# A change to a kernel

A Trainium2 kernel in Tile. Each change is traced through the code before it is run; then its result is given, and at the end why.

## The inputs

From the reference program:

~~~python
D_MODEL = 2048
BATCH = 1
SEQ = 256
DEPTH = 1
N_ATT_HEADS = 8
HEAD_DIM = 128
ATT_WIDTH = N_ATT_HEADS * HEAD_DIM
MOBA_BLOCK = 256
MOBA_TOPK = 3
Q_CHUNK = 128
N_SGU_GROUPS = 8
SGU_GROUP_DIM = 128
SGU_WIDTH = N_SGU_GROUPS * SGU_GROUP_DIM
SGU_CHUNK = 128
IN_SPLITS = (ATT_WIDTH, ATT_WIDTH, ATT_WIDTH, ATT_WIDTH,
             SGU_WIDTH, SGU_WIDTH, SGU_WIDTH,
             D_MODEL, D_MODEL)
IN_WIDTH = 4 * ATT_WIDTH + 3 * SGU_WIDTH + 2 * D_MODEL
EPS = 1e-6
NEG_INF = -1e30
kernel_name = "hybrid_moba_gmlp_gated_layer"
_drawn_inputs = setup_inputs
def setup_inputs(seed: int = 0) -> dict:
    key = jax.random.key(seed)
    ks = jax.random.split(key, 12)
    f32 = jnp.float32
    x = jax.random.normal(ks[0], (BATCH, SEQ, D_MODEL), f32)
    norm_g = 1.0 + 0.02 * jax.random.normal(ks[1], (DEPTH, D_MODEL), f32)
    w_in = jax.random.normal(ks[2], (DEPTH, D_MODEL, IN_WIDTH), f32) * D_MODEL ** -0.5
    q_norm_g = 1.0 + 0.02 * jax.random.normal(ks[3], (DEPTH, HEAD_DIM), f32)
    k_norm_g = 1.0 + 0.02 * jax.random.normal(ks[4], (DEPTH, HEAD_DIM), f32)
    sgu_norm_g = 1.0 + 0.02 * jax.random.normal(ks[5], (DEPTH, SGU_GROUP_DIM), f32)
    w_spatial = jax.random.normal(ks[6], (DEPTH, N_SGU_GROUPS, SGU_CHUNK, SGU_CHUNK), f32) * SGU_CHUNK ** -0.5
    b_spatial = 1.0 + 0.1 * jax.random.normal(ks[7], (DEPTH, N_SGU_GROUPS, SGU_CHUNK), f32)
    w_proj_a = jax.random.normal(ks[8], (DEPTH, ATT_WIDTH, D_MODEL), f32) * ATT_WIDTH ** -0.5
    w_proj_b = jax.random.normal(ks[9], (DEPTH, SGU_WIDTH, D_MODEL), f32) * SGU_WIDTH ** -0.5
    w_out = jax.random.normal(ks[10], (DEPTH, D_MODEL, D_MODEL), f32) * D_MODEL ** -0.5
    return {"x": x, "norm_g": norm_g, "w_in": w_in, "q_norm_g": q_norm_g,
            "k_norm_g": k_norm_g, "sgu_norm_g": sgu_norm_g, "w_spatial": w_spatial,
            "b_spatial": b_spatial, "w_proj_a": w_proj_a, "w_proj_b": w_proj_b,
            "w_out": w_out}
def setup_inputs(seed=0):
    import zlib
    import numpy as np
    out = dict(_drawn_inputs(seed))
    spreads = {}
    factors = {'norm_g': 6.342, 'q_norm_g': 8.0, 'k_norm_g': 8.0, 'sgu_norm_g': 8.0, 'b_spatial': 2.845}
    for name, (base, spread) in spreads.items():
        noise = np.random.default_rng([zlib.crc32(name.encode()), seed]).standard_normal(out[name].shape)
        drawn = base * np.exp(spread * noise) if base else spread * noise
        out[name] = __import__('jax').numpy.asarray(drawn.astype(out[name].dtype))
    for name, factor in factors.items():
        out[name] = (out[name] * factor).astype(out[name].dtype)
    return out
~~~

## The kernel

This version passes the check below.

~~~python
import inspect
from contextlib import ExitStack
import numpy as np
import concourse.bacc as bacc
import concourse.bass as bass
import concourse.tile as tile
from concourse import mybir
from concourse.bass_utils import run_bass_kernel_spmd
from concourse.masks import make_identity
from concourse._compat import with_exitstack
F32 = mybir.dt.float32
F32R = mybir.dt.float32r
BF16 = mybir.dt.bfloat16
U8 = mybir.dt.uint8
AF = mybir.ActivationFunctionType
ALU = mybir.AluOpType
AX = mybir.AxisListType
P = 128
S = 256
D = 2048
KT = D // P
H = 8
EPS = 1e-6
NEG_INF = -1e30
ATT_SCALE = P ** -0.5
WORDS = 2048
B = 512
COLS = {"q": 0, "k": 1024, "v": 2048, "za": 3072, "ub": 4096, "vb": 5120, "zb": 6144,
        "ga": 7168, "gb": 9216}
SK = (0, 1, 2, 3)
MIXED = (4, 5, 0, 1, 6, 2, 3, 7)
LATE = (5, 6, 0, 1, 2, 3, 4, 7)
GATE = (5, 0, 1, 6, 2, 3, 4, 7)
OUT = ((0, 1, 2, 4, 3, 5, 6, 7), (4, 0, 1, 5, 2, 3, 6, 7))
PLAIN = (0, 1, 2, 3, 4, 5, 6, 7)
GATE6 = (6, 0, 1, 2, 3, 4, 5, 7)
ORDER = {"vb": (4, 5, 6, 0, 1, 2, 3, 7)}
FIVE = ("g",)
SIX = ()
SCRATCH = ("vb", "ub", "zb", "g", "out")
NVEC = KT + 2 + H
def sevens(name, c):
    return SK + (4, 5)[:2 if name == "g" and c in SIX else name in FIVE]
def schedule():
    s = []
    def quad(name, c, order):
        s.extend(("quad", name, c, kp, n) for n, kp in enumerate(order))
    quad("q", 0, PLAIN)
    for name in ("k", "v", "za", "vb", "ub", "zb"):
        quad(name, 0, ORDER.get(name, MIXED))
    for c in range(4):
        quad("g", c, GATE6 if c in SIX else GATE)
        s.extend(("proj", "proj", c, q, q) for q in range(4))
    for c in range(2):
        quad("out", c, OUT[c])
    return s
@with_exitstack
def hybrid_layer_kernel(
    ctx: ExitStack,
    tc: tile.TileContext,
    w: bass.AP,
    xT: bass.AP,
    x: bass.AP,
    wsT: bass.AP,
    sg: bass.AP,
    out: bass.AP,
):
    nc = tc.nc
    G = schedule()
    NG = len(G)
    const = ctx.enter_context(tc.tile_pool(name="const", bufs=1))
    big = ctx.enter_context(tc.tile_pool(name="big", bufs=10))
    unit = ctx.enter_context(tc.tile_pool(name="unit", bufs=10))
    wpool = ctx.enter_context(tc.tile_pool(name="wpool", bufs=6))
    small = ctx.enter_context(tc.tile_pool(name="small", bufs=4))
    psum = ctx.enter_context(tc.tile_pool(name="psum", bufs=1, space=bass.MemoryType.PSUM))
    dram = ctx.enter_context(tc.tile_pool(name="dram", bufs=1, space=bass.MemoryType.DRAM))
    def slot(dtype, name):
        return big.tile([P, WORDS], dtype, tag="big", name=name)
    def u(name, dtype=F32):
        return unit.tile([P, B], dtype, tag="u", name=name)
    def bank(b, name):
        return psum.tile([P, B], F32, tag=f"b{b}", name=name)
    def f(ap):
        return ap.bitcast(F32)
    engines = (mybir.EngineType.SP, mybir.EngineType.Pool, mybir.EngineType.Activation, mybir.EngineType.DVE,
               mybir.EngineType.PE)
    ctx.enter_context(tc.manual_schedule(engines=set(engines)))
    raw, wh, wl, th, tl = {}, {}, {}, {}, {}
    pre = {}
    ring = [dram.tile([P, B], F32, tag=f"ring{n}", name=f"ring{n}") for n in range(10)]
    def strassen(i):
        if i >= NG or G[i][0] != "quad" or G[i][1] == G[0][1]:
            return False
        return G[i][3] in sevens(*G[i][1:3])
    def load_piece(i, a, b):
        nc.sync.dma_start(raw[i][:, a:b], w[i, :, a:b])
    def new_raw(i):
        raw[i] = wpool.tile([P, WORDS], F32, tag="raw", bufs=4, name=f"raw{i}")
    def pre_copy(i):
        if i < NG and strassen(i) and G[i][1] in SCRATCH:
            pre[i] = ring[len(pre) % len(ring)]
            nc.sync.dma_start(pre[i], w[i, :, 0:B])
    def pre_sum(i):
        if i in pre:
            nc.gpsimd.dma_start(pre[i], w[i, :, B:2 * B], accum_op=ALU.add)
    def load(i, pieces=1):
        if i >= NG:
            return
        new_raw(i)
        if i in pre:
            nc.sync.dma_start(raw[i][:, 0:B], pre[i])
            load_piece(i, B, WORDS)
            return
        n = WORDS // pieces
        for a in range(pieces):
            load_piece(i, a * n, (a + 1) * n)
    def halve(h, l, r):
        nc.scalar.copy(h, r)
        nc.vector.tensor_tensor(l, r, f(h), op=ALU.subtract)
    def split(i, pieces=1, js=None, mid=(), late=()):
        def run(hook):
            for fn, a in hook:
                fn(*a)
        if i >= NG:
            run(mid)
            run(late)
            return
        r = raw[i]
        if not strassen(i):
            if i not in wh:
                wh[i] = wpool.tile([P, WORDS], F32R, tag="wh", bufs=3, name=f"wh{i}")
                wl[i] = wpool.tile([P, WORDS], F32R, tag="wl", bufs=3, name=f"wl{i}")
            n = WORDS // pieces
            for j in js or range(pieces):
                sl = slice(j * n, (j + 1) * n)
                halve(wh[i][:, sl], wl[i][:, sl], r[:, sl])
            run(mid)
            run(late)
            return
        t = wpool.tile([P, 3 * B], F32, tag="t", bufs=1, name=f"t{i}")
        wh[i] = wpool.tile([P, WORDS], F32R, tag="wh", bufs=3, name=f"wh{i}")
        wl[i] = wpool.tile([P, WORDS], F32R, tag="wl", bufs=3, name=f"wl{i}")
        th[i] = wpool.tile([P, 3 * B], F32R, tag="th", bufs=3, name=f"th{i}")
        tl[i] = wpool.tile([P, 3 * B], F32R, tag="tl", bufs=2, name=f"tl{i}")
        T1, T2, T3 = (t[:, a * B:(a + 1) * B] for a in range(3))
        if i in pre:
            nc.scalar.copy(wh[i], r)
            run(mid)
        else:
            nc.scalar.copy(wh[i][:, B:], r[:, B:])
            run(mid)
            nc.vector.tensor_tensor(r[:, 0:B], r[:, 0:B], r[:, B:2 * B], op=ALU.add)
            nc.scalar.copy(wh[i][:, 0:B], r[:, 0:B])
        nc.vector.tensor_tensor(T2, r[:, 0:B], r[:, 2 * B:3 * B], op=ALU.add)
        nc.vector.tensor_tensor(T1, T2, r[:, B:2 * B], op=ALU.subtract)
        nc.vector.tensor_tensor(T3, T2, r[:, 3 * B:], op=ALU.add)
        nc.scalar.copy(th[i], t)
        run(late)
        nc.vector.tensor_tensor(wl[i], r, f(wh[i]), op=ALU.subtract)
        nc.vector.tensor_tensor(tl[i], t, f(th[i]), op=ALU.subtract)
    X = {}
    def heads(ap):
        return ap.rearrange("p (h d) -> p h d", d=P)
    xv = u("xv")
    vec0 = xv[:, 0:NVEC]
    vec = const.tile([P, NVEC], F32, name="vec")
    xt = [slot(F32, f"xt{i}").rearrange("p (k t) -> p k t", t=S) for i in range(2)]
    xh, xl = [], []
    def load_x(p0, p1):
        nc.sync.dma_start(xt[p0 // 8][:, p0 % 8:(p1 - 1) % 8 + 1, :],
                          xT[:, NVEC + p0 * S:NVEC + p1 * S].rearrange("p (k t) -> p k t", t=S))
    new_raw(0)
    nc.sync.dma_start(xv[:, 0:NVEC + S], xT[:, 0:NVEC + S])
    load_piece(0, 0, B)
    load_piece(0, B, 2 * B)
    load_x(1, 2)
    load_piece(0, 2 * B, WORDS)
    load_x(2, 4)
    load(1, pieces=2)
    load_x(4, 8)
    load(2, pieces=2)
    load_x(8, 10)
    load(3, pieces=2)
    load_x(10, 12)
    load_x(12, 16)
    xn = [slot(F32, f"xnat{m}") for m in range(2)]
    def load_nat():
        for m in range(2):
            nc.sync.dma_start(xn[m], x[m * P:(m + 1) * P, :])
    for i in range(2):
        xh.append(slot(F32R, f"xuh{i}").rearrange("p (k t) -> p k t", t=S))
        xl.append(slot(F32R, f"xul{i}").rearrange("p (k t) -> p k t", t=S))
    warm = unit.tile([P, B], BF16, tag="u", name="warm")
    nc.vector.memset(warm, 0.0)
    ps_w = bank(0, "ps_w")
    for _ in range(8):
        nc.tensor.matmul(ps_w, warm[:, 0:P], warm, start=True, stop=True)
    def split_x(kp, js=None):
        i, a = kp // 4, 2 * (kp % 4)
        for j in js or range(2):
            src = xv[:, NVEC:NVEC + S] if kp + j == 0 else xt[i][:, a + j, :]
            nc.scalar.activation(xt[i][:, a + j, :], src, AF.Copy, scale=vec0[:, 2 * kp + j:2 * kp + j + 1])
        sl = slice(a + js[0], a + js[0] + 1) if js else slice(a, a + 2)
        src = xt[i][:, sl, :]
        nc.scalar.copy(xh[i][:, sl, :], src)
        nc.vector.tensor_tensor(xl[i][:, sl, :], src, f(xh[i][:, sl, :]), op=ALU.subtract)
    ident = const.tile([P, P], F32, name="ident")
    make_identity(nc, ident)
    mhalf = const.tile([P, 8], F32, name="mhalf")
    nc.gpsimd.memset(mhalf[:, 0:4], -0.5)
    ninf = mhalf[:, 4:5]
    nc.gpsimd.memset(ninf, NEG_INF)
    tri_f = u("tri_f").rearrange("p (h t) -> p h t", t=P)
    nc.gpsimd.memset(tri_f, 1.0)
    nc.gpsimd.affine_select(out=tri_f, in_=tri_f, pattern=[[0, 4], [1, P]], base=0,
                            channel_multiplier=-1, compare_op=ALU.is_gt, fill=0.0)
    tri = const.tile([P, 4, P], U8, name="tri")
    nc.gpsimd.tensor_copy(tri, tri_f)
    gain = const.tile([P, P], F32, name="gain")
    def load_mix():
        X["ws"] = [u(f"ws{c}") for c in range(2)]
        for c in range(2):
            t = heads(X["ws"][c])
            nc.sync.dma_start(t, wsT[:, 4 * c:4 * c + 4, :])
        nc.sync.dma_start(gain, bass.AP(tensor=sg.tensor, offset=sg.offset, ap=[[0, P], [1, P]]))
    def causal_mix():
        for c in range(2):
            t = heads(X["ws"][c])
            nc.gpsimd.affine_select(out=t, in_=t, pattern=[[0, 4], [1, P]], base=0,
                                    channel_multiplier=-1, compare_op=ALU.is_ge, fill=0.0)
    rstd = const.tile([P, 2], F32, name="rstd")
    ssum = const.tile([P, 2], F32, name="ssum")
    def rsqrt(dst, src, n, count):
        ms = small.tile([P, 8], F32, tag="ms", name="ms")
        nc.vector.tensor_scalar(ms[:, :n], src, 1.0 / count, EPS, op0=ALU.mult, op1=ALU.add)
        nc.gpsimd.tensor_tensor(dst, ms[:, :n], mhalf[:, :n], op=ALU.pow)
    def stats():
        for m in range(2):
            nc.scalar.activation(xn[m], xn[m], AF.Square, accum_out=ssum[:, m:m + 1])
        rsqrt(rstd, ssum, 2, D)
    def spare(t):
        return t.rearrange("p (k h) t -> p k h t", h=2)[:, :, 0, P:]
    def forms_4():
        Fs = u("F4").rearrange("p (a k t) -> p a k t", a=4, t=P)
        four_forms(Fs, xt[1][:, 0:2, :])
        X["F4"] = Fs[:, :, 0]
    F5h, F5l = (const.tile([P, B], F32R, name=n).rearrange("p (a k t) -> p a k t", a=4, t=P) for n in ("F5h", "F5l"))
    def forms_5():
        Fs = u("F5").rearrange("p (a k t) -> p a k t", a=4, t=P)
        four_forms(Fs, xt[1][:, 2:4, :])
        nc.scalar.copy(F5h, Fs)
        nc.vector.tensor_tensor(F5l, Fs, f(F5h), op=ALU.subtract)
    def halves_4():
        nc.scalar.copy(spare(xh[0]), X["F4"])
        nc.vector.tensor_tensor(spare(xl[0]), X["F4"], f(spare(xh[0])), op=ALU.subtract)
    def forms(src, name):
        src = xt[0] if src == "x" else X[src, 0]
        Fs = slot(F32, f"F{name}").rearrange("p (a k t) -> p a k t", a=4, t=P)
        four_forms(Fs, src)
        X["F", name] = Fs
    def four_forms(Fs, src):
        X4 = src.rearrange("p (k h) t -> p k h t", h=2)
        a11, a12, a21, a22 = X4[:, :, 0, 0:P], X4[:, :, 1, 0:P], X4[:, :, 0, P:], X4[:, :, 1, P:]
        F = [Fs[:, a] for a in range(4)]
        nc.vector.tensor_tensor(F[0], a22, a21, op=ALU.subtract)
        nc.vector.scalar_tensor_tensor(F[1], F[0], -1.0, a11, op0=ALU.mult, op1=ALU.subtract)
        nc.vector.tensor_tensor(F[2], a11, a21, op=ALU.subtract)
        nc.vector.tensor_tensor(F[3], a12, F[1], op=ALU.add)
    def halves_h(name):
        Fh = X["Fh", name] = slot(F32R, f"Fh{name}").rearrange("p (a k t) -> p a k t", a=4, t=P)
        nc.scalar.copy(Fh, X["F", name])
    def halves_l(name):
        Fl = X["Fl", name] = slot(F32R, f"Fl{name}").rearrange("p (a k t) -> p a k t", a=4, t=P)
        nc.vector.tensor_tensor(Fl, X["F", name], f(X["Fh", name]), op=ALU.subtract)
    def three(acc, hi, lo, bh, bl, start, stop, first=False):
        order = ((lo, bh), (hi, bh), (hi, bl))
        if first:
            order = ((hi, bh), (lo, bh), (hi, bl))
        for n, (a, b) in enumerate(order):
            nc.tensor.matmul(acc, a, b, start=(start and n == 0), stop=(stop and n == 2))
    BLK = {"12": 0, "11": 1, "22": 2, "21": 3}
    def direct(L, hs, ls, i, kp, start, stop):
        t, a = kp // 4, 2 * (kp % 4)
        order = [(c, kh) for c in range(4) for kh in range(2)]
        if i == 0:
            order = [(c, kh) for kh in range(2) for col in (1, 0) for c in (col, 2 + col)]
        for c, kh in order:
            r, col = c // 2, c % 2
            hi = hs[t][:, a + kh, r * P:(r + 1) * P]
            lo = ls[t][:, a + kh, r * P:(r + 1) * P]
            o = BLK[f"{kh + 1}{col + 1}"] * B
            three(L[c], hi, lo, wh[i][:, o:o + B], wl[i][:, o:o + B], start[c == 3] and kh == 0, stop and kh == 1,
                  first=(i == 0))
    def seven(E, L, i, kp, first, last, started, hs, ls, Fh, Fl):
        a = 2 * (kp % 4)
        def A(kh, r):
            return hs[kp // 4][:, a + kh, r * P:(r + 1) * P], ls[kp // 4][:, a + kh, r * P:(r + 1) * P]
        def Fm(n):
            if G[i][1] != "out" and kp == 4:
                return spare(hs[0])[:, n], spare(ls[0])[:, n]
            if G[i][1] != "out" and kp == 5:
                return F5h[:, n, 0], F5l[:, n, 0]
            return Fh[:, n, kp % 4, :], Fl[:, n, kp % 4, :]
        def W(b):
            o = BLK[b] * B
            return wh[i][:, o:o + B], wl[i][:, o:o + B]
        def T(n):
            if n == 0:
                return W("12")
            return th[i][:, (n - 1) * B:n * B], tl[i][:, (n - 1) * B:n * B]
        for acc, (hi, lo), (bh, bl) in ((L[0], A(1, 0), W("21")), (L[1], Fm(3), W("22")), (E[0], A(0, 0), W("11")),
                                       (E[3], Fm(0), T(0)), (E[2], Fm(2), T(1)), (E[1], Fm(1), T(2)),
                                       (L[2], A(1, 1), T(3))):
            three(acc, hi, lo, bh, bl, first if any(acc is e for e in E) else not started, last and any(acc is e for e in E))
    def early(E, name, res=None):
        c11, h, c22, c12 = (u(f"{name}_{n}") for n in ("c11", "h", "c22", "c12"))
        nc.scalar.copy(c11, E[0])
        nc.vector.tensor_tensor(h, E[1], c11, op=ALU.add)
        nc.vector.tensor_tensor(c12, E[3], h, op=ALU.add)
        nc.vector.tensor_tensor(h, E[2], h, op=ALU.add)
        nc.vector.tensor_tensor(c22, E[3], h, op=ALU.add)
        if res:
            for t, r, op in ((c11, res[0], ALU.add), (c12, res[1], ALU.subtract), (h, res[2], ALU.add),
                             (c22, res[3], ALU.subtract)):
                nc.vector.tensor_tensor(t, t, r, op=op)
        return c11, c12, h, c22
    def final_one(L, e, j, sl=slice(0, B)):
        nc.vector.tensor_tensor(e[j][:, sl], L[j][:, sl], e[j][:, sl], op=ALU.subtract if j % 2 else ALU.add)
    def final(L, e):
        for j in range(4):
            final_one(L, e, j)
        c11, c12, h, c22 = e
        return [[c11, c12], [h, c22]]
    QUARTERS = ((0, 0), (1, 0), (0, 1), (1, 1))
    def squares(name, n):
        m, c = QUARTERS[n]
        C = X[name][m][c]
        ss = X["ss", name, n] = small.tile([P, 4], F32, tag="ss", bufs=8, name="ss")
        junk = u("junk")
        scale = rstd[:, m:m + 1] if name == "k" else 1.0
        for h in range(4):
            nc.scalar.activation(junk[:, h * P:(h + 1) * P], C[:, h * P:(h + 1) * P], AF.Square,
                                 scale=scale, accum_out=ss[:, h:h + 1])
    def root(name, n):
        X["rs", name, n] = small.tile([P, 4], F32, tag="rs", bufs=8, name="rs")
        rsqrt(X["rs", name, n], X["ss", name, n], 4, P)
    def norm(name, n):
        m, c = QUARTERS[n]
        C = X[name][m][c]
        rs = X["rs", name, n]
        if name == "k":
            nc.scalar.activation(rs, rs, AF.Copy, scale=rstd[:, m:m + 1])
        for h in range(4):
            sl = C[:, h * P:(h + 1) * P]
            nc.scalar.activation(sl, sl, AF.Copy, scale=rs[:, h:h + 1])
        if name == "vb":
            t = heads(C)
            nc.vector.tensor_tensor(t, t, gain[:, None, :].to_broadcast([P, 4, P]), op=ALU.mult)
    def func(name, fn):
        for m in range(2):
            for c in range(2):
                nc.scalar.activation(X[name][m][c], X[name][m][c], fn, scale=rstd[:, m:m + 1])
    def transpose4(b, src, name):
        ps = bank(b, name)
        for h in range(4):
            nc.tensor.transpose(ps[:, h * P:(h + 1) * P], src[:, h * P:(h + 1) * P], ident)
        return ps.rearrange("p (h t) -> p h t", t=P)
    def turn_qk(name, banks):
        dst = X[name + "T"] = slot(F32, name + "T").rearrange("p (h t) -> p h t", t=S)
        col = KT + (0 if name == "q" else 1)
        ps = [transpose4(banks[n], X[name][m][c], f"ps_{name}T{m}{c}") for n, (m, c) in enumerate(QUARTERS)]
        yield
        for (m, c), ps in zip(QUARTERS, ps):
            nc.scalar.activation(dst[:, 4 * c:4 * c + 4, m * P:(m + 1) * P], ps, AF.Copy, scale=vec[:, col:col + 1])
    def score(banks):
        X["S1"] = slot(F32, "S1").rearrange("p (h t) -> p h t", t=S)
        for hg in range(2):
            X["S0", hg] = u(f"S0{hg}").rearrange("p (h t) -> p h t", t=P)
        qT, kT = X["qT"], X["kT"]
        n = 0
        for hg in range(2):
            for c, b in ((0, 0), (1, 0), (1, 1)):
                ps = bank(banks[n % 4], f"ps_s{c}{hg}{b}")
                n += 1
                for h in range(4):
                    nc.tensor.matmul(ps[:, h * P:(h + 1) * P], qT[:, 4 * hg + h, c * P:(c + 1) * P],
                                     kT[:, 4 * hg + h, b * P:(b + 1) * P], start=True, stop=True)
                pv = ps.rearrange("p (h t) -> p h t", t=P)
                dst = X["S0", hg] if c == 0 else X["S1"][:, 4 * hg:4 * hg + 4, b * P:(b + 1) * P]
                nc.scalar.copy(dst, pv)
                if b == c:
                    nc.vector.copy_predicated(dst, tri, ninf[:, None, :].to_broadcast([P, 4, P]))
    def scores(hg, c):
        return X["S0", hg] if c == 0 else X["S1"][:, 4 * hg:4 * hg + 4, :]
    def soft_max(hg):
        for c in range(2):
            mx = small.tile([P, 4], F32, tag="mx", name="mx")
            nc.vector.reduce_max(mx, scores(hg, c), axis=AX.X)
            nm = X["nm", c, hg] = small.tile([P, 4], F32, tag="nm", name="nm")
            nc.vector.tensor_scalar_mul(nm, mx, -ATT_SCALE)
    def soft_exp(hg):
        for c in range(2):
            s = scores(hg, c)
            sm = X["sm", c, hg] = small.tile([P, 4], F32, tag="sm", name="sm")
            for h in range(4):
                nc.scalar.activation(s[:, h, :], s[:, h, :], AF.Exp, bias=X["nm", c, hg][:, h:h + 1],
                                     scale=ATT_SCALE, accum_out=sm[:, h:h + 1])
    def soft_sum(hg):
        for c in range(2):
            rc = X["rc", c, hg] = small.tile([P, 4], F32, tag="rc", bufs=4, name="rc")
            nc.vector.reciprocal(rc, X["sm", c, hg])
    def turn_p(hg, banks):
        pt = X["PT", hg] = slot(F32, f"PT{hg}")[:, 0:12 * P].rearrange("p (n h t) -> p n h t", n=3, t=P)
        PS = []
        for n, (c, b) in enumerate(((0, 0), (1, 0), (1, 1))):
            s = scores(hg, c)
            PS.append(bank(banks[n], f"ps_p{hg}{n}"))
            for h in range(4):
                nc.tensor.transpose(PS[n][:, h * P:(h + 1) * P], s[:, h, b * P:(b + 1) * P], ident)
        yield
        for n, (c, b) in enumerate(((0, 0), (1, 0), (1, 1))):
            ps = PS[n]
            nc.scalar.activation(pt[:, n], ps.rearrange("p (h t) -> p h t", t=P), AF.Copy, scale=rstd[:, b:b + 1])
    def attend(hg, banks):
        v, pt = X["v"], X["PT", hg]
        for c in range(2):
            ps = bank(banks[c], f"ps_a{hg}{c}")
            for h in range(4):
                sl = slice(h * P, (h + 1) * P)
                nc.tensor.matmul(ps[:, sl], pt[:, c, h, :], v[0][hg][:, sl], start=True, stop=(c == 0))
                if c == 1:
                    nc.tensor.matmul(ps[:, sl], pt[:, 2, h, :], v[1][hg][:, sl], start=False, stop=True)
            za = X["za"][c][hg]
            for h in range(4):
                sl = slice(h * P, (h + 1) * P)
                nc.scalar.activation(za[:, sl], za[:, sl], AF.Copy, scale=X["rc", c, hg][:, h:h + 1])
            with tc.high_priority():
                nc.vector.tensor_tensor(za, ps, za, op=ALU.mult)
    def mix(banks):
        PS = []
        for n, (m, c) in enumerate(QUARTERS):
            ps = bank(banks[n], f"ps_m{c}{m}")
            for j in range(4):
                sl = slice(j * P, (j + 1) * P)
                nc.tensor.matmul(ps[:, sl], X["ws"][c][:, sl], X["vb"][m][c][:, sl], start=True, stop=True)
            PS.append(ps)
        yield
        for c in range(2):
            for m in range(2):
                vn, ps = X["vb"][m][c], PS[2 * c + m]
                for j in range(4):
                    sl = slice(j * P, (j + 1) * P)
                    g = KT + 2 + 4 * c + j
                    nc.scalar.activation(vn[:, sl], ps[:, sl], AF.Identity, bias=vec[:, g:g + 1])
    def spatial():
        for m in range(2):
            for c in range(2):
                nc.vector.tensor_tensor(X["ub"][m][c], X["ub"][m][c], X["vb"][m][c], op=ALU.mult)
    def gate_b():
        for m in range(2):
            for c in range(2):
                nc.vector.tensor_tensor(X["zb"][m][c], X["zb"][m][c], X["ub"][m][c], op=ALU.mult)
    def halves(dst_h, dst_l, ps):
        nc.scalar.copy(dst_h, ps)
        nc.vector.tensor_tensor(dst_l, ps, f(dst_h), op=ALU.subtract)
    def turn_z(name, banks):
        X[name + "h"] = slot(F32R, name + "h").rearrange("p (k t) -> p k t", t=S)
        X[name + "l"] = slot(F32R, name + "l").rearrange("p (k t) -> p k t", t=S)
        ps = [transpose4(banks[n], X[name][m][c], f"ps_{name}{m}{c}") for n, (m, c) in enumerate(QUARTERS)]
        yield
        for (m, c), ps in zip(QUARTERS, ps):
            d = (slice(None), slice(4 * c, 4 * c + 4), slice(m * P, (m + 1) * P))
            halves(X[name + "h"][d], X[name + "l"][d], ps)
    def turn_m(c, ms, banks):
        i = c % 2
        for a in ("mh", "ml") + (("mf",) if i == 0 else ()):
            if (a, i) not in X:
                X[a, i] = slot(F32 if a == "mf" else F32R, f"{a}{i}").rearrange("p (k t) -> p k t", t=S)
        PS = [transpose4(b, X["m", c][m], f"ps_mT{c}{m}") for m, b in zip(ms, banks)]
        yield
        for m, ps in zip(ms, PS):
            d = (slice(None), slice(c // 2, 8, 2), slice(m * P, (m + 1) * P))
            if i == 0:
                nc.scalar.copy(X["mf", i][d], ps)
            if c == 0 and m == 1:
                continue
            halves(X["mh", i][d], X["ml", i][d], ps)
    def merge(c, Y):
        g = X["g", c]
        for m in range(2):
            nc.vector.tensor_tensor(g[m][0], Y[m], g[m][0], op=ALU.mult)
        for m in range(2):
            nc.vector.tensor_tensor(g[m][1], Y[2 + m], g[m][1], op=ALU.mult)
            nc.vector.tensor_tensor(g[m][0], g[m][0], g[m][1], op=ALU.add)
        X["m", c] = [g[0][0], g[1][0]]
    def mm_rows(acc, hl, i, kts, k0, first, last, by_row=False):
        order = [(kk, m) for kk in range(4) for m in range(2)]
        if by_row:
            order = [(kk, m) for m in range(2) for kk in range(4)]
        for kk, m in order:
            hi, lo = hl(k0 + kk, m)
            three(acc[m], hi, lo, wh[i][:, kk * B:(kk + 1) * B], wl[i][:, kk * B:(kk + 1) * B],
                  first and kk == 0, last and kk == 3)
    xres = {}
    def load_res(c):
        xres[c] = [u(f"xres{c}{j}") for j in range(4)]
        for j, t in enumerate(xres[c]):
            m, o = j // 2, (2 * c + j % 2) * B
            nc.scalar.dma_start(t, x[m * P:(m + 1) * P, o:o + B])
    def post_out(c, L, e):
        for j in range(4):
            m, o = j // 2, (2 * c + j % 2) * B
            pieces = 2 if (c, j) == (1, 3) else 1
            n = B // pieces
            for a in range(pieces):
                sl = slice(a * n, (a + 1) * n)
                final_one(L, e, j, sl)
                nc.sync.dma_start(out[m * P:(m + 1) * P, o + a * n:o + (a + 1) * n], e[j][:, sl])
    first = {}
    for i, g in enumerate(G):
        first.setdefault((g[1], g[2]), i)
    later = {}
    def at(i, fn, *a, when="post"):
        later.setdefault((i, when), []).append((fn, a))
    free = {}
    def aux(fn, *a, n0=0, n1=4):
        fn(*a, free["banks"][n0:n1])
    i0 = first["q", 0]
    at(i0 + 3, load_nat)
    at(i0 + 4, lambda: nc.scalar.copy(vec, vec0))
    at(i0 + 4, forms_4)
    at(i0 + 4, forms_5)
    at(i0 + 5, forms, "x", "x")
    at(i0 + 5, stats)
    at(i0 + 6, halves_h, "x")
    at(i0 + 6, halves_l, "x")
    at(i0 + 8, halves_4)
    def normalise(name, i):
        for n in range(4):
            at(i + n, squares, name, n)
            at(i + 1 + n, root, name, n)
            at(i + 2 + n, norm, name, n)
    i0 = first["k", 0]
    normalise("q", i0 + 1)
    i0 = first["v", 0]
    at(i0 + 0, turn_qk, "q", None)
    normalise("k", i0 + 1)
    i0 = first["za", 0]
    at(i0 + 0, turn_qk, "k", None)
    at(i0 + 1, score, None)
    for hg in range(2):
        at(i0 + 2 + hg, soft_max, hg)
        at(i0 + 3 + hg, soft_exp, hg, when="mid")
        at(i0 + 4 + hg, soft_sum, hg)
    i0 = first["vb", 0]
    at(i0 + 0, turn_p, 0, None)
    at(i0 + 0, func, "za", AF.Silu, when="mid")
    at(i0 + 1, turn_p, 1, None)
    at(i0 + 1, attend, 0, None)
    at(i0 + 2, attend, 1, None)
    at(i0 + 3, load_mix)
    i0 = first["ub", 0]
    at(i0 + 0, turn_z, "za", None)
    at(i0 + 0, causal_mix)
    at(i0 + 1, func, "vb", AF.Gelu_apprx_tanh, when="mid")
    normalise("vb", i0 + 2)
    i0 = first["zb", 0]
    at(i0 + 0, mix, None)
    at(i0 + 1, func, "ub", AF.Gelu_apprx_tanh, when="mid")
    at(i0 + 2, spatial)
    i0 = first["g", 0]
    at(i0 + 1, func, "zb", AF.Silu, when="mid")
    at(i0 + 5, gate_b)
    at(first["proj", 0] + 0, turn_z, "zb", "late")
    i0 = first["proj", 3]
    at(i0 - 1, turn_m, 0, (0, 1), "E23")
    at(i0 + 0, turn_m, 2, (0, 1), "L01")
    at(i0 + 1, forms, "mf", "m")
    at(i0 + 2, halves_h, "m", when="mid")
    at(i0 + 2, halves_l, "m")
    at(i0 + 2, turn_m, 1, (0, 1), "L23")
    i0 = first["out", 0]
    at(i0 + 0, turn_m, 3, (0,), "L3")
    at(i0 + 1, turn_m, 3, (1,), "L3")
    at(i0 + 2, load_res, 0)
    at(first["out", 1] - 1, load_res, 1)
    split_x(0, [0])
    split(0, 4, [0])
    split(0, 4, [1])
    split_x(0, [1])
    split(0, 4, [2])
    split(0, 4, [3])
    for kp in range(1, 4):
        split_x(kp)
        if kp < 2:
            split(kp, 4)
    def fac(name):
        if name == "out":
            return [X.get(("mh", i)) for i in range(2)], [X.get(("ml", i)) for i in range(2)]
        return xh, xl
    def direct22(i):
        return any(not strassen(j) for j in range(i - G[i][4], i))
    SOON = {first["proj", 3] + 3}
    E, L = [0, 2, 4, 3], [1, 5, 6, 7]
    e = None
    def take(i, when):
        return later.pop((i, when), [])
    def run(todo, i):
        for fn, a in todo:
            a = list(a)
            if a and fn in (turn_qk, score, turn_p, attend, turn_z, mix, turn_m):
                if a[-1] is None:
                    a[-1] = list(E)
                    if fn is turn_p and a[0] == 1:
                        a[-1] = [E[3], E[0], E[1]]
                    if fn is attend:
                        a[-1] = E[2 * a[0]:]
                elif a[-1] == "late":
                    a[-1] = E[2:4] + L[0:2]
                elif a[-1] == "E23":
                    a[-1] = E[2:4]
                elif a[-1] == "L01":
                    a[-1] = L[0:2]
                elif a[-1] == "L23":
                    a[-1] = L[2:4]
                elif a[-1] == "L3":
                    a[-1] = L[3:4]
            rest = fn(*a)
            if inspect.isgenerator(rest):
                next(rest)
                if fn in (turn_qk, turn_z, turn_m):
                    at(i + 1, next, rest, None, when="mid")
                else:
                    next(rest, None)
    for i, (kind, name, c, kp, n) in enumerate(G):
        if i:
            load(i + 3)
        pre_copy(i + 11)
        pre_sum(i + 8)
        plain = i < 8
        done = []
        if kind == "quad":
            if n == 0:
                if i and G[i - 1][0] == "quad":
                    E, L = L, E
                Lt = [bank(b, f"acc_{name}{c}_{j}") for j, b in enumerate(L[:3])]
                Et, begun = None, False
            if len(Lt) == 3 and (plain or not strassen(i)):
                Lt.append(bank(L[3], f"acc_{name}{c}_3"))
            if strassen(i) and Et is None:
                Et = [bank(b, f"seven_{name}{c}_{j}") for j, b in enumerate(E)]
            if strassen(i):
                left = [j for j in range(i + 1, i + 8 - n) if strassen(j)]
                f8 = "m" if name == "out" else "x"
                seven(Et, Lt, i, kp, not begun, not left, n > 0, *fac(name), X["Fh", f8], X["Fl", f8])
                begun = True
                if not left:
                    done.append(("early", Et, f"{name}{c}", xres.get(c) if name == "out" else None))
            else:
                direct(Lt, *fac(name), i, kp, (n == 0, not direct22(i)), n == 7)
            if n == 7:
                done.append(("quad", Lt))
        elif kind == "proj":
            if n % 2 == 0:
                Y = (Y if n else []) + [bank(E[n + m], f"y{n}_{c}{m}") for m in range(2)]
            z = ("za", "zb")[n // 2]
            def hl(k, m):
                return (X[z + "h"][:, k, m * P:(m + 1) * P], X[z + "l"][:, k, m * P:(m + 1) * P])
            mm_rows(Y[n // 2 * 2:], hl, i, None, 4 * (n % 2), n % 2 == 0, n % 2 == 1)
            if n == 3:
                done.append(("proj", Y))
        def evacuate(i=i, name=name, c=c, plain=plain, done=done):
            nonlocal e
            for what, *a in done:
                if what == "early":
                    e = early(*a)
                elif what == "proj":
                    merge(c, *a)
                elif plain:
                    X[name] = [[u(f"{name}{m}{j}") for j in range(2)] for m in range(2)]
                    for j in range(4):
                        nc.scalar.activation(X[name][j // 2][j % 2], a[0][j], AF.Copy, scale=rstd[:, j // 2:j // 2 + 1])
                elif name == "out":
                    post_out(c, a[0], e)
                elif name == "g":
                    X["g", c] = final(a[0], e)
                    at(i + 1, func, ("g", c), AF.Sigmoid, when="mid")
                else:
                    X[name] = final(a[0], e)
        run(take(i, "pre"), i)
        soon = i in SOON
        split(i + 2, 2 if i < 2 else 1, mid=take(i, "mid"), late=[(evacuate, ())] if soon else ())
        if i < 4:
            split_x(i + 4)
        if not soon:
            evacuate()
        run(take(i, "post"), i)
def weight_stream(w_in, w_proj_a, w_proj_b, w_out):
    g = []
    wi = w_in.reshape(KT, P, -1)
    wo = w_out.reshape(KT, P, -1)
    pa = w_proj_a.reshape(8, P, -1)
    pb = w_proj_b.reshape(8, P, -1)
    for kind, name, c, kp, n in schedule():
        if kind == "quad":
            if name == "g":
                c0 = [COLS["ga"] + c * B, COLS["gb"] + c * B]
            elif name == "out":
                c0 = [2 * c * B, (2 * c + 1) * B]
            else:
                c0 = [COLS[name], COLS[name] + B]
            src = wo if name == "out" else wi
            blk = {f"{a + 1}{b + 1}": src[kp + 8 * a, :, c0[b]:c0[b] + B] for a in range(2) for b in range(2)}
            g.append(np.concatenate([blk["12"], blk["11"], blk["22"], blk["21"]], axis=1))
        else:
            q = n % 2
            g.append((pa, pb)[n // 2][4 * q:4 * q + 4, :, c * B:(c + 1) * B].transpose(1, 0, 2).reshape(P, WORDS))
    return np.ascontiguousarray(np.stack(g))
def kernel(x, norm_g, w_in, q_norm_g, k_norm_g, sgu_norm_g, w_spatial, b_spatial,
           w_proj_a, w_proj_b, w_out):
    x = np.asarray(x)
    xs = x[0]
    pair = [kp + 8 * h for kp in range(8) for h in range(2)]
    ins = {
        "w": weight_stream(*(np.asarray(a)[0] for a in (w_in, w_proj_a, w_proj_b, w_out))),
        "xT": np.ascontiguousarray(np.concatenate(
            [np.asarray(norm_g)[0].reshape(KT, P)[pair].T, np.asarray(q_norm_g)[0][:, None],
             np.asarray(k_norm_g)[0][:, None], np.asarray(b_spatial)[0].T,
             xs.reshape(S, KT, P)[:, pair].transpose(2, 1, 0).reshape(P, KT * S)], axis=1)),
        "x": np.ascontiguousarray(xs),
        "wsT": np.ascontiguousarray(np.asarray(w_spatial)[0].transpose(2, 0, 1)),
        "sg": np.ascontiguousarray(np.asarray(sgu_norm_g)[0]),
    }
    nc = bacc.Bacc("TRN2", target_bir_lowering=False, num_devices=1, dynamic_dma_scratch_size=1024)
    args = [nc.dram_tensor(f"in_{n}", a.shape, mybir.dt.from_np(a.dtype), kind="ExternalInput").ap()
            for n, a in ins.items()]
    args.append(nc.dram_tensor("out_0", (S, D), F32, kind="ExternalOutput").ap())
    with tile.TileContext(nc) as tc:
        hybrid_layer_kernel(tc, *args)
    r = run_bass_kernel_spmd(nc, [{f"in_{n}": a for n, a in ins.items()}], core_ids=[0])
    return r.results[0]["out_0"].reshape(x.shape)
~~~

## The check

Each version is built for the chip and then run in the instruction-level simulator with its race detector on. The run must end, and the outputs must be finite and agree with the reference within bounds. A version can fail by a data race, a semaphore race, a deadlock, NaN or inf, wrong values, a read of memory that it has not written, or a refusal by the build. The simulator fills memory that was never written with NaN and refuses most reads of bytes that still belong to an earlier tile. Tile gives a tile its slot at its first write; tiles of one tag take their slots in the order in which the code first writes them, while other ready work may be reordered; a deadlock over slots is found when the kernel is built.

## Change 1, to the kernel above

~~~diff
--- before.py
+++ after.py
@@ -30,17 +30,16 @@
 SK = (0, 1, 2, 3)
 MIXED = (4, 5, 0, 1, 6, 2, 3, 7)
 LATE = (5, 6, 0, 1, 2, 3, 4, 7)
-GATE = (5, 0, 1, 6, 2, 3, 4, 7)
-OUT = ((0, 1, 2, 4, 3, 5, 6, 7), (4, 0, 1, 5, 2, 3, 6, 7))
+OUT = ((3, 0, 1, 5, 2, 4, 6, 7), (4, 0, 1, 5, 2, 3, 6, 7))
 PLAIN = (0, 1, 2, 3, 4, 5, 6, 7)
 GATE6 = (6, 0, 1, 2, 3, 4, 5, 7)
 ORDER = {"vb": (4, 5, 6, 0, 1, 2, 3, 7)}
-FIVE = ("g",)
-SIX = ()
 SCRATCH = ("vb", "ub", "zb", "g", "out")
 NVEC = KT + 2 + H
 def sevens(name, c):
-    return SK + (4, 5)[:2 if name == "g" and c in SIX else name in FIVE]
+    if name == "out":
+        return ((0, 1, 2, 4), SK)[c]
+    return SK + ((4, 5) if name == "g" and c else ())
 def schedule():
     s = []
     def quad(name, c, order):
@@ -49,7 +48,7 @@
     for name in ("k", "v", "za", "vb", "ub", "zb"):
         quad(name, 0, ORDER.get(name, MIXED))
     for c in range(4):
-        quad("g", c, GATE6 if c in SIX else GATE)
+        quad("g", c, GATE6 if c else MIXED)
         s.extend(("proj", "proj", c, q, q) for q in range(4))
     for c in range(2):
         quad("out", c, OUT[c])
@@ -280,28 +279,30 @@
         for n, (a, b) in enumerate(order):
             nc.tensor.matmul(acc, a, b, start=(start and n == 0), stop=(stop and n == 2))
     BLK = {"12": 0, "11": 1, "22": 2, "21": 3}
-    def direct(L, hs, ls, i, kp, start, stop):
+    def direct(L, hs, ls, i, kp, start, stop, hook=None):
         t, a = kp // 4, 2 * (kp % 4)
         order = [(c, kh) for c in range(4) for kh in range(2)]
         if i == 0:
             order = [(c, kh) for kh in range(2) for col in (1, 0) for c in (col, 2 + col)]
-        for c, kh in order:
+        for j, (c, kh) in enumerate(order):
+            if hook and j == 6:
+                hook()
             r, col = c // 2, c % 2
             hi = hs[t][:, a + kh, r * P:(r + 1) * P]
             lo = ls[t][:, a + kh, r * P:(r + 1) * P]
             o = BLK[f"{kh + 1}{col + 1}"] * B
             three(L[c], hi, lo, wh[i][:, o:o + B], wl[i][:, o:o + B], start[c == 3] and kh == 0, stop and kh == 1,
                   first=(i == 0))
-    def seven(E, L, i, kp, first, last, started, hs, ls, Fh, Fl):
+    def seven(E, L, i, kp, first, last, started, hs, ls, Fh, Fl, hook=None):
         a = 2 * (kp % 4)
         def A(kh, r):
             return hs[kp // 4][:, a + kh, r * P:(r + 1) * P], ls[kp // 4][:, a + kh, r * P:(r + 1) * P]
         def Fm(n):
-            if G[i][1] != "out" and kp == 4:
+            if kp == 4 and G[i][1] != "out":
                 return spare(hs[0])[:, n], spare(ls[0])[:, n]
-            if G[i][1] != "out" and kp == 5:
+            if kp > 3:
                 return F5h[:, n, 0], F5l[:, n, 0]
-            return Fh[:, n, kp % 4, :], Fl[:, n, kp % 4, :]
+            return Fh[:, n, kp, :], Fl[:, n, kp, :]
         def W(b):
             o = BLK[b] * B
             return wh[i][:, o:o + B], wl[i][:, o:o + B]
@@ -309,22 +310,24 @@
             if n == 0:
                 return W("12")
             return th[i][:, (n - 1) * B:n * B], tl[i][:, (n - 1) * B:n * B]
-        for acc, (hi, lo), (bh, bl) in ((L[0], A(1, 0), W("21")), (L[1], Fm(3), W("22")), (E[0], A(0, 0), W("11")),
+        for j, (acc, (hi, lo), (bh, bl)) in enumerate(((L[0], A(1, 0), W("21")), (L[1], Fm(3), W("22")), (E[0], A(0, 0), W("11")),
                                        (E[3], Fm(0), T(0)), (E[2], Fm(2), T(1)), (E[1], Fm(1), T(2)),
-                                       (L[2], A(1, 1), T(3))):
+                                       (L[2], A(1, 1), T(3)))):
+            if hook and j == 5:
+                hook()
             three(acc, hi, lo, bh, bl, first if any(acc is e for e in E) else not started, last and any(acc is e for e in E))
     def early(E, name, res=None):
-        c11, h, c22, c12 = (u(f"{name}_{n}") for n in ("c11", "h", "c22", "c12"))
+        c11, h, c21, c12 = (u(f"{name}_{n}") for n in ("c11", "h", "c21", "c12"))
         nc.scalar.copy(c11, E[0])
         nc.vector.tensor_tensor(h, E[1], c11, op=ALU.add)
         nc.vector.tensor_tensor(c12, E[3], h, op=ALU.add)
-        nc.vector.tensor_tensor(h, E[2], h, op=ALU.add)
-        nc.vector.tensor_tensor(c22, E[3], h, op=ALU.add)
+        nc.vector.tensor_tensor(c21, E[2], h, op=ALU.add)
+        nc.vector.tensor_tensor(h, E[2], c12, op=ALU.add)
         if res:
-            for t, r, op in ((c11, res[0], ALU.add), (c12, res[1], ALU.subtract), (h, res[2], ALU.add),
-                             (c22, res[3], ALU.subtract)):
+            for t, r, op in ((c11, res[0], ALU.add), (c12, res[1], ALU.subtract), (c21, res[2], ALU.add),
+                             (h, res[3], ALU.subtract)):
                 nc.vector.tensor_tensor(t, t, r, op=op)
-        return c11, c12, h, c22
+        return c11, c12, c21, h
     def final_one(L, e, j, sl=slice(0, B)):
         nc.vector.tensor_tensor(e[j][:, sl], L[j][:, sl], e[j][:, sl], op=ALU.subtract if j % 2 else ALU.add)
     def final(L, e):
@@ -475,6 +478,8 @@
     def turn_m(c, ms, banks):
         i = c % 2
         for a in ("mh", "ml") + (("mf",) if i == 0 else ()):
+            if i and "m4" not in X:
+                X["m4"] = u("m4").rearrange("p (h t) -> p h t", t=S)
             if (a, i) not in X:
                 X[a, i] = slot(F32 if a == "mf" else F32R, f"{a}{i}").rearrange("p (k t) -> p k t", t=S)
         PS = [transpose4(b, X["m", c][m], f"ps_mT{c}{m}") for m, b in zip(ms, banks)]
@@ -483,9 +488,18 @@
             d = (slice(None), slice(c // 2, 8, 2), slice(m * P, (m + 1) * P))
             if i == 0:
                 nc.scalar.copy(X["mf", i][d], ps)
+            else:
+                nc.scalar.copy(X["m4"][:, c // 2, m * P:(m + 1) * P], ps[:, 0, :])
             if c == 0 and m == 1:
-                continue
+                d, ps = (d[0], slice(6, 7), d[2]), ps[:, 3:4]
             halves(X["mh", i][d], X["ml", i][d], ps)
+    def forms_m4():
+        Fs = u("F4m").rearrange("p (a k t) -> p a k t", a=4, t=P)
+        four_forms(Fs, X["m4"])
+        X["F4m"] = Fs
+    def halves_m4():
+        nc.scalar.copy(F5h, X["F4m"])
+        nc.vector.tensor_tensor(F5l, X["F4m"], f(F5h), op=ALU.subtract)
     def merge(c, Y):
         g = X["g", c]
         for m in range(2):
@@ -581,8 +595,9 @@
     at(i0 + 2, halves_l, "m")
     at(i0 + 2, turn_m, 1, (0, 1), "L23")
     i0 = first["out", 0]
-    at(i0 + 0, turn_m, 3, (0,), "L3")
-    at(i0 + 1, turn_m, 3, (1,), "L3")
+    at(i0 + 0, turn_m, 3, (0, 1), "E01", when="in")
+    at(i0 + 1, forms_m4)
+    at(i0 + 2, halves_m4)
     at(i0 + 2, load_res, 0)
     at(first["out", 1] - 1, load_res, 1)
     split_x(0, [0])
@@ -606,7 +621,7 @@
     e = None
     def take(i, when):
         return later.pop((i, when), [])
-    def run(todo, i):
+    def run(todo, i, hold=None):
         for fn, a in todo:
             a = list(a)
             if a and fn in (turn_qk, score, turn_p, attend, turn_z, mix, turn_m):
@@ -618,6 +633,8 @@
                         a[-1] = E[2 * a[0]:]
                 elif a[-1] == "late":
                     a[-1] = E[2:4] + L[0:2]
+                elif a[-1] == "E01":
+                    a[-1] = E[0:2]
                 elif a[-1] == "E23":
                     a[-1] = E[2:4]
                 elif a[-1] == "L01":
@@ -629,7 +646,9 @@
             rest = fn(*a)
             if inspect.isgenerator(rest):
                 next(rest)
-                if fn in (turn_qk, turn_z, turn_m):
+                if hold:
+                    at(i, next, rest, None, when=hold)
+                elif fn in (turn_qk, turn_z, turn_m):
                     at(i + 1, next, rest, None, when="mid")
                 else:
                     next(rest, None)
@@ -640,6 +659,9 @@
         pre_sum(i + 8)
         plain = i < 8
         done = []
+        inner = take(i, "in")
+        def inside(inner=inner, i=i):
+            run(inner, i, "pre")
         if kind == "quad":
             if n == 0:
                 if i and G[i - 1][0] == "quad":
@@ -653,12 +675,12 @@
             if strassen(i):
                 left = [j for j in range(i + 1, i + 8 - n) if strassen(j)]
                 f8 = "m" if name == "out" else "x"
-                seven(Et, Lt, i, kp, not begun, not left, n > 0, *fac(name), X["Fh", f8], X["Fl", f8])
+                seven(Et, Lt, i, kp, not begun, not left, n > 0, *fac(name), X["Fh", f8], X["Fl", f8], inside)
                 begun = True
                 if not left:
                     done.append(("early", Et, f"{name}{c}", xres.get(c) if name == "out" else None))
             else:
-                direct(Lt, *fac(name), i, kp, (n == 0, not direct22(i)), n == 7)
+                direct(Lt, *fac(name), i, kp, (n == 0, not direct22(i)), n == 7, inside)
             if n == 7:
                 done.append(("quad", Lt))
         elif kind == "proj":
~~~

### Trace

1. The diff, in order.
 - `GATE`, `FIVE` and `SIX` go. `OUT[0]` becomes (3,0,1,5,2,4,6,7). `sevens` gives out0 (0,1,2,4), out1 SK, g0 SK, and g1..g3 SK+(4,5).
 - `quad("g", ...)` uses MIXED for c=0, else GATE6.
 - `direct` and `seven` take a `hook`, called before entry 6 or entry 5. `Fm` picks F5h/F5l for kp>3, except kp 4 outside out.
 - `early` writes c21 separately and reuses h for c22.
 - `turn_m` adds X["m4"] (tag u, viewed [P,2,256]), and for c=0, m=1 it now writes one column block of mh0/ml0.
 - `forms_m4` and `halves_m4` are new: F4m (tag u), and a rewrite of F5h/F5l.
 - `turn_m(3)` moves to when="in" with banks E[0:2]. `run` gains `hold`, and the main loop gains `inner`/`inside`.

2. Names and orders. Is a removed name still used? GATE, FIVE and SIX occurred only in `sevens` and the g quad, and both lines are replaced. `weight_stream` builds from the same `schedule()`, so kp and streamed weights stay paired. Old `[:name in FIVE]` was `[:True]`, giving (4,), so kp 5 is newly a seven in g1..g3.

3. kp 5 in g. `Fm` reads `F5h[:, n, 0]`. `forms_5` at q+4 reads `xt[1][:, 2:4, :]`, which is kp 5 (a=2). `split_x(i + 4)` scales kp 5 at i=1, so it is written before. F5h is [P,4,1,128] and each entry is [P,128], the stationary shape. kp 4 still goes to `spare`, and kp 0..3 index Fh by kp, equal to the old kp % 4. The spare area overwrites half 0, rows 128+, of xh[0] after q; only a direct kp 0..3 would need it, and every later x quad has SK as sevens.

4. Accumulation flags. In g1, n=0 is kp 6 direct: L[0..2] start by n==0, and L[3] by `not direct22(i)`, an empty range, so True. n=1..6 are sevens: E starts at n=1 (`not begun`) and L does not (`n > 0`). kp 5 at n=6 has empty `left`, so E stops there. n=7 is direct and stops L; direct22 is True, so L[3] adds. In out0, n=0 starts all L, sevens run at n=1,2,4,5, direct at 3,6,7, and `early` follows n=5. In g0 the sevens are n=2,3,5,6, and n=0,1 are direct. Each bank gets one starting write before any adding write, as the PSUM page of the Trainium skill requires.

5. Six sevens in a row in g1. Can t/th/tl slots lock? At trip i the matmuls of i are issued, then split(i+2). tl has 2 slots, for i+1 and i+2; those of i are released by matmuls already issued. th and wh have 3. t has 1, and its last reader, the tl subtraction, precedes the next write. For the DRAM ring, copy is at i+11 and load at i+3, so at most 9 consecutive entries overlap against 10 ring tiles. No cycle.

6. `early` algebra. h=E1+c11; c12=E3+h; c21=E2+h; then h=E2+c12=E2+E3+E1+c11, equal to the old c22. The residual loop, which alters c12, follows that read. The return order c11,c12,c21,h matches `final_one`'s signs and the res indices. Each DVE add has one PSUM input, which the Trainium skill's PSUM page demands. The first-write order is four u tiles, as before.

7. Out0 kp 3 direct needs mh0 blocks 6 and 7 for both row halves. Block 7 comes from turn_m(2), all rows, in mid of proj3+1. Block 6, m=0, comes from turn_m(0) with slice(0,8,2). Does block 6, m=1 exist? The old `continue` skipped it; now `d, ps = (d[0], slice(6, 7), d[2]), ps[:, 3:4]` writes it, with h=3 being column tile 3, i.e. kp 3 half 0. Both sides are [P,1,128]. It is written in mid of proj3+0, before out0. Blocks 0, 2, 4 with m=1 stay unwritten in mh0: are they read? kp 0,1,2 are sevens in both out quads, and A(0,1) is absent from seven's seven products. kp 3 is a seven in out1. Closed.

8. Out0 kp 4 as a seven. A() reads mh1 blocks 0 and 1, from turn_m(1) and turn_m(3). Fm reads F5h. m4 half 0 is written in mid of proj3+3 (`c // 2` = 0, m=0 and 1), half 1 by turn_m(3). `ps[:, 0, :]` is h=0: kt 4 and kt 12, the two halves of kp 4. forms_m4 runs at out0+1 post, halves_m4 at out0+2 post, and kp 4 is n=5. The last old F5h reader is g3 kp 5, issued earlier, and const tile dependencies are tracked. Shapes [P,4,1,128] agree.

9. The hook. At out0 n=0, `take(i, "in")` gives turn_m(3). `run` resolves "E01" to E[0:2]; no swap occurs because G[i-1] is proj. X["m",3] must exist: proj3+3 is in SOON, so merge(3) runs inside split(out0+1) as `late`, earlier in code. Banks E0,E1 held y0 tiles whose last reader is that merge, and their transposes sit between L accumulations in other banks. `hold="pre"` registers next at (i,"pre"), and `run(take(i, "pre"), i)` comes after the matmuls, so the generator finishes in the same trip, before E tiles of out0 are written at n=1. The hook calls only once per trip; other trips have an empty list.

10. Slots of tag u, 10 in all. g3's early: m0,m1,m2 hold 6, plus 4, exactly 10. Does m4 overflow? Its slot is taken at first write, in mid of proj3+3, after the transposes of m0, m2, m1 were issued (proj3-1, +0, +2). Live then: g3's 4 plus m4, 5. merge writes in place. At out0+2: m4, F4m and four xres, at most 6, since m3 was transposed at n=0. At early out0: four xres plus four e, with m4 and F4m done; 8. xres1 loads after early consumed xres0: 8. At g0's early: zb 4 plus 4, ub released by gate_b at g0+5. No lock over slots.

11. The big pool takes no new tile, and the new u tiles use existing slots, so space is unchanged. The added scalar copies go PSUM to SBUF in F32, legal for ScalarE by the Trainium skill's PSUM page. The step-8 copies sit on ACT after transposes already issued, with no circular wait.

12. Weighing. No fault followed from any step. The riskiest new access is the read of mh0 block 6, rows 128+, by the direct kp 3 product; it is closed by the `slice(6, 7)` / `ps[:, 3:4]` line. Next is the F5h reuse, closed by halves_m4 at out0+2 before n=5. The forecast is a pass.

Verdict before the run: it passes the check (chance of passing: 88 in 100).

### Result

The version passed the check.

## Why change 1 passed

A near version read memory that it had not written, or went out of bounds:

~~~text
RuntimeError: Attempt to read data for sbuf tensor ml0_4370 (id: 593) accessed memory that's potentially conflicting with
  - xul0_114 (line 81, id: 17)
~~~

From that version to this one:

~~~diff
--- before.py
+++ after.py
@@ -31,11 +31,8 @@
 MIXED = (4, 5, 0, 1, 6, 2, 3, 7)
 LATE = (5, 6, 0, 1, 2, 3, 4, 7)
-GATE = (5, 0, 1, 6, 2, 3, 4, 7)
 OUT = ((3, 0, 1, 5, 2, 4, 6, 7), (4, 0, 1, 5, 2, 3, 6, 7))
 PLAIN = (0, 1, 2, 3, 4, 5, 6, 7)
 GATE6 = (6, 0, 1, 2, 3, 4, 5, 7)
 ORDER = {"vb": (4, 5, 6, 0, 1, 2, 3, 7)}
-FIVE = ("g",)
-SIX = ()
 SCRATCH = ("vb", "ub", "zb", "g", "out")
 NVEC = KT + 2 + H
@@ -43,5 +40,5 @@
     if name == "out":
         return ((0, 1, 2, 4), SK)[c]
-    return SK + (4, 5)[:2 if name == "g" and c in SIX else name in FIVE]
+    return SK + ((4, 5) if name == "g" and c else ())
 def schedule():
     s = []
@@ -52,5 +49,5 @@
         quad(name, 0, ORDER.get(name, MIXED))
     for c in range(4):
-        quad("g", c, GATE6 if c in SIX else GATE)
+        quad("g", c, GATE6 if c else MIXED)
         s.extend(("proj", "proj", c, q, q) for q in range(4))
     for c in range(2):
@@ -321,15 +318,15 @@
             three(acc, hi, lo, bh, bl, first if any(acc is e for e in E) else not started, last and any(acc is e for e in E))
     def early(E, name, res=None):
-        c11, h, c22, c12 = (u(f"{name}_{n}") for n in ("c11", "h", "c22", "c12"))
+        c11, h, c21, c12 = (u(f"{name}_{n}") for n in ("c11", "h", "c21", "c12"))
         nc.scalar.copy(c11, E[0])
         nc.vector.tensor_tensor(h, E[1], c11, op=ALU.add)
         nc.vector.tensor_tensor(c12, E[3], h, op=ALU.add)
-        nc.vector.tensor_tensor(h, E[2], h, op=ALU.add)
-        nc.vector.tensor_tensor(c22, E[3], h, op=ALU.add)
+        nc.vector.tensor_tensor(c21, E[2], h, op=ALU.add)
+        nc.vector.tensor_tensor(h, E[2], c12, op=ALU.add)
         if res:
-            for t, r, op in ((c11, res[0], ALU.add), (c12, res[1], ALU.subtract), (h, res[2], ALU.add),
-                             (c22, res[3], ALU.subtract)):
+            for t, r, op in ((c11, res[0], ALU.add), (c12, res[1], ALU.subtract), (c21, res[2], ALU.add),
+                             (h, res[3], ALU.subtract)):
                 nc.vector.tensor_tensor(t, t, r, op=op)
-        return c11, c12, h, c22
+        return c11, c12, c21, h
     def final_one(L, e, j, sl=slice(0, B)):
         nc.vector.tensor_tensor(e[j][:, sl], L[j][:, sl], e[j][:, sl], op=ALU.subtract if j % 2 else ALU.add)
@@ -495,5 +492,5 @@
                 nc.scalar.copy(X["m4"][:, c // 2, m * P:(m + 1) * P], ps[:, 0, :])
             if c == 0 and m == 1:
-                continue
+                d, ps = (d[0], slice(6, 7), d[2]), ps[:, 3:4]
             halves(X["mh", i][d], X["ml", i][d], ps)
     def forms_m4():
~~~

The weakest place is the first trip of out0. `OUT` now starts with kp 3, and `sevens` gives out0 `(0, 1, 2, 4)`, so kp 3 goes through `direct`. With `t, a = kp // 4, 2 * (kp % 4)`, a is 6, and `direct` reads blocks 6 and 7 of mh0 and ml0 for both row halves.

Block 7 comes whole from `turn_m(2)`. Block 6 comes from `turn_m(0)`, whose `slice(c // 2, 8, 2)` covers 0, 2, 4 and 6. For m = 1 the passing version runs `d, ps = (d[0], slice(6, 7), d[2]), ps[:, 3:4]` and then `halves`, so column tile 3 fills block 6. Blocks 0, 2 and 4 stay unwritten there for m = 1, but kp 0 to 2 are sevens in both out quads, and `seven` never takes `A(0, 1)`.

The near version has `continue` on that line. Its message names a read of ml0 over xul0. The rule is the checker's, stated under The check: most reads of bytes that still belong to an earlier tile are refused. The message gives no block, but by the code it is block 6, rows 128 and up: that is the only part of ml0 that is read and not written, and `three` begins with `(lo, bh)`, so ml0 is met before mh0. The other differing hunks add no read of ml0.

On a chip. No chip run of this version is shown, and a pass in the simulator leaves that open.

The trace in hindsight. The forecast was right, and for the real reason. Step 7 decided it: it asked who writes block 6 for m = 1, named the old `continue`, and checked that blocks 0, 2 and 4 are not read. The near run confirms that risk.

Step 6 is false in "Each DVE add has one PSUM input": the adds on E[1], E[2] and E[3] have one, but the four residual operations have none. The PSUM page's limit is at most one, so nothing fails. Step 11 is false in "The added scalar copies go PSUM to SBUF in F32": `nc.scalar.copy(F5h, X["F4m"])` reads SBUF and writes an F32R tile, and the new block 6 copy into mh0 also writes F32R. The kernel already makes copies of both kinds, so nothing fails there either.

The pass settles in the simulator the six sevens in a row in step 5 and the hook in step 9, and at the build that the slots of steps 5 and 10 do not lock. No step names a second fault.

To carry over. When a reordering turns a block product into a direct one, list the row and column blocks that the direct form reads, and check that each is written, above all where the code skips a write because the old order never read it.
